# A change to a kernel

A Trainium2 kernel in raw Bass. Each change is traced through the code before it is run; then its result is given, and at the end why.

## The inputs

From the reference program:

~~~python
D_MODEL = 1024
BATCH = 1
SEQ = 256
DEPTH = 1
GRID_W = 64
CTX_LEN = 256
HGRN_HEADS = 4
HGRN_DK = 128
HGRN_DV = 128
HGRN_WIDTH = HGRN_HEADS * HGRN_DK
HGRN_CHUNK = 64
SGU_GROUPS = 4
SGU_CHUNK = 128
SGU_WIDTH = 512
SGU_GROUP_DIM = SGU_WIDTH // SGU_GROUPS
ROWS_PER_SGU_CHUNK = SGU_CHUNK // GRID_W
N_EXPERTS = 16
EXPERT_FF = 2048
CAPACITY_FACTOR = 2
N_MOD = 6
EPS = 1e-6
IN_COLS = 5 * HGRN_WIDTH + 2 * SGU_WIDTH + 2 * D_MODEL
GLA_HEADS = 4
GLA_DK = 128
GLA_DV = 256
GLA_KW = GLA_HEADS * GLA_DK
GLA_VW = GLA_HEADS * GLA_DV
GATE_RANK = 16
GATE_NORMALIZER = 16.0
GLA_CHUNK = 64
CONV_WIDTH = 1024
CONV_GROUPS = 8
CONV_K = 3
PLE_DIM = 256
SPLITS = [GLA_KW, GLA_KW, GLA_VW, GLA_VW, GATE_RANK,
          CONV_WIDTH, CONV_WIDTH, CONV_WIDTH, CONV_WIDTH,
          D_MODEL, D_MODEL]
IN_COLS_2 = sum(SPLITS)
_drawn_inputs = setup_inputs
def setup_inputs(seed=0):
    out = dict(first_inputs(seed))
    for name, value in second_inputs(seed + 1).items():
        if name != "x":
            out[name + "_2"] = value
    return out
def setup_inputs(seed=0):
    import zlib
    import numpy as np
    out = dict(_drawn_inputs(seed))
    spreads = {}
    factors = {'ctx': 7.957,
     'c_ctx': 7.812,
     'norm_ffn_w': 3.087,
     'hgrn_lb_logits': 6.969,
     'hgrn_norm_w': 5.081,
     'sgu_norm_w': 5.005,
     'sgu_b': 5.274,
     'b_merge_2': 8.0,
     'b_gk_2': 8.0,
     'gla_norm_g_2': 4.485,
     'norm_ple_g_2': 22.341}
    for name, (base, spread) in spreads.items():
        noise = np.random.default_rng([zlib.crc32(name.encode()), seed]).standard_normal(out[name].shape)
        drawn = base * np.exp(spread * noise) if base else spread * noise
        out[name] = __import__('jax').numpy.asarray(drawn.astype(out[name].dtype))
    for name, factor in factors.items():
        out[name] = (out[name] * factor).astype(out[name].dtype)
    return out
~~~

## The kernel

This version passes the check below. Parts that the changes do not touch are left out, as marked.

~~~python
from contextlib import ExitStack
import numpy as np
import concourse.bass as bass
from concourse import mybir
F32 = mybir.dt.float32
U8 = mybir.dt.uint8
FR = mybir.dt.float32r
ALU = mybir.AluOpType
ACT = mybir.ActivationFunctionType
AX = mybir.AxisListType.X
T = 256
D = 1024
# ... lines 13 to 18 left out
VEC = dict(c=16, ada_b=48, nmix=8, nffn=8, lb=16, hgn=4, sgn=4, fnw=8, nm2=8, bm2=16, bgk=4, gng=2,
# ... lines 20 to 33 left out
    def at(self, *event):
        return self.sem, self.value[event] if self.counted else self.step
# ... lines 36 to 43 left out
def program(nc, a, out):
    ctx = ExitStack()
    with ctx:
# ... lines 47 to 54 left out
        def put(name, n, at=None, dtype=F32):
# ... lines 56 to 60 left out
        def both(name, n, at=None):
# ... lines 62 to 68 left out
        B = [ctx.enter_context(nc.psum_tensor(f"B{i}", [128, 512], F32))[:, :] for i in range(8)]
        slots_at = pos[0]
        slots, slots_r = zip(*[both(f"wslot{i}", SLOT) for i in range(BASE)])
        slots, slots_r = list(slots), list(slots_r)
        XX = v8(put("x", 2048))
        vec = put("vec", VN)
        ones = put("ones", 128)
        ident = put("ident", 128)
        iot = put("iota", 32)
        cms = put("masks", 288)
        msk = cms.bitcast(U8).rearrange("p (s i) -> p s i", s=9)
        csil_at = pos[0]
        csil = put("csil", 256).rearrange("p (k r) -> p k r", k=8)
        mod = put("mod", 96).rearrange("p (m r) -> p m r", r=2)
        swm = put("swm", 16).rearrange("p (k r) -> p k r", r=2)
        swf = put("swf", 8)
        lbv_at = pos[0]
        lbv = put("lbv", 32)
        ctmp = put("ctmp", 64)
        wr = put("wr", 128).rearrange("p (k n) -> p k n", k=8)
        pos[0] += 32
        affk_at = pos[0]
        pos[0] += 64
        zone = pos[0]
        page = lambda i: zone + i * SLOT
        slots += [put(f"xslot{i}", SLOT, page(i)) for i in range(MORE)]
        HTh_at = zone
        HTh = v8(put("hh", 4096, dtype=FR))
        pt_at = pos[0]
        PT0 = put("PT", 2048)
        PT = PT0.rearrange("p (j h i) -> p j h i", j=2, h=4)
        kb, qT = v4(put("kb", 1024)), v4(put("qT", 1024))
        e_at = pos[0]
        EK, EQ = v4(put("EK", 1024)), v4(put("EQ", 1024))
        vx = v2(put("vx", 1024))
        St = put("St", 1024).rearrange("p (d n) -> p d n", d=2)
        HT0, HTl0 = both("h", 4096)
        XC_at = pos[0]
        XC = v8(put("ctx", 2048))
        HT, HTl = v8(HT0), v8(HTl0)
        WH = [put(f"whi{i}", 2048, dtype=FR) for i in range(3)]
        vc0 = put("vc", 1024)
        vc, gT = v2(vc0), v4(vc0)
        wtok_at = pos[0]
        wtok0, MGl0 = both("wtok", 2048)
        wtok, SB = v2(wtok0), v8(wtok0)
        bf0, oTh0 = both("bf", 1024)
        bb0, uTh0 = both("bb", 1024)
        kf0, oTl0 = both("kf", 1024)
        bf, bb, kf, oT = v4(bf0), v4(bb0), v4(kf0), v4(kf0)
        m_at = pos[0]
        MK, MQ = v4(put("MK", 1024)), v4(put("MQ", 1024))
        MGh = v8(put("mgh", 2048, XC_at, FR))
        u_at = pos[0]
        uT0, uTl0 = both("uT", 1024)
        uT = v4(uT0)
        oTh, oTl, uTh, uTl = v4(oTh0), v4(oTl0), v4(uTh0), v4(uTl0)
        svt = v2(put("svt", 1024))
        tmp = [put(f"tmp{i}", 512) for i in range(6)]
        wst = v4(put("wst", 512))
# ... lines 129 to 134 stand in the diff
        pos[0] = page(12)
        wrs, wrb = (put(n_, 128).rearrange("p (k n) -> p k n", k=8) for n_ in ("wrs", "wrb"))
        ffs, ffp, lgb, rsc = put("ffs", 16), put("ffp", 16), put("lgb", 16), put("rsc", 8)
        wrb_sum = put("wrbsum", 16)
        af, wk_ = put("af", 256), put("wk", 256)
        m8, sm = put("m8", 32), put("sm", 64)
        H2k = v2(put("h2k", 2048, page(13)))
        XS = [v8(put(f"xs{i}", 2048, page(14 + i))) for i in range(2)]
        sqn = v8(put("sqn", 2048, page(14)))
        pos[0] = page(16)
        Pm = put("pick", 1024).rearrange("p (i e s) -> p i e s", i=2, e=16)
        PR = put("pr", 256).rearrange("p (i r s) -> p i r s", i=2, r=4)
        Gt = put("gt", 256)
        sgm = put("sgm", 512)
        YE = put("ye", 1024)
        hid, hidT = put("hid", 512), put("hidT", 512)
        assert pos[0] <= page(18)
        pp0 = put("pp", 2048, page(18))
        affk = put("affk", 32, affk_at).rearrange("p (i n) -> p i n", i=2)
        posk = put("posk", 32, affk_at + 32).rearrange("p (i n) -> p i n", i=2)
        gkw0, gkl_ = both("gkw", 128, lbv_at)
        gkh_ = put("gkh", 128, lbv_at + 128, FR)
        WH2 = [put(f"whj{i}", 2048, page(p), FR) for i, p in enumerate((14, 15, 6))]
        YH, YL = v8(put("yh", 2048, page(7), FR)), v8(put("yl", 2048, page(8), FR))
        SQ3 = put("sq3", 2048, page(9))
        vk0 = put("vk", 2048, page(10))
        vk = v2(vk0)
        sqa, sqb = v8(SQ3), v8(vk0)
        pos[0] = page(11)
        rs3, rt3, rr, gkl, wgk, rrc = (put(n_, m) for n_, m in (
            ("rs3", 256), ("rt3", 256), ("rr", 256), ("gkl", 256), ("wgk", 512), ("rrc", 8)))
        HNh = v8(put("hnh", 2048, page(12), FR))
        hn, hnl = both("hn", 2048, page(13))
        c2, c2l = both("c2", 2048, page(0))
        PT2, mg2l = both("PT2", 2048, page(1))
        UU0 = put("UU", 2048, page(2))
        UU, MGh2 = v8(UU0), v8(put("mgh2", 2048, page(2), FR))
        qq = put("qk", 2048, page(3))
        q2, k2 = v4(qq[:, 0:1024]), v4(qq[:, 1024:2048])
        K2_, Q2_ = v4(put("E2k", 1024, page(4))), v4(put("E2q", 1024, page(4) + 1024))
        o2h = v8(put("o2h", 2048, page(4), FR))
        MK2, MQ2 = v4(put("M2k", 1024, page(5))), v4(put("M2q", 1024, page(5) + 1024))
        GC = v8(put("GC", 2048, page(5)))
        GA = v8(put("GA", 2048, page(9)))
        C2h = v8(put("c2h", 2048, page(7), FR))
        o2_, o2l = both("o2", 2048, page(8))
        pos[0] = page(16)
        tp2 = [put(f"tp{i}", 512) for i in range(6)]
        b2 = v4(put("b2", 1024))
        HN, C2, o2, MG2 = v8(hn), v8(c2), v8(o2_), v8(PT2)
        HNl, C2l, o2l, MGl2 = v8(hnl), v8(c2l), v8(o2l), v8(mg2l)
        PTv = PT2.rearrange("p (j h i) -> p j h i", j=2, h=4)
        def vc_(name, i=0, n=1):
            return vec[:, VOFF[name] + i:VOFF[name] + i + n]
        lb = lambda d, h: lbv[:, 4 * d + h:4 * d + h + 1]
        olb = lambda d, h: lbv[:, 8 + 4 * d + h:9 + 4 * d + h]
        one = ones[:, 0:1]
        onr = one.broadcast_to([128, 256])
        def split(x, s):
            return x.rearrange("p h (n w t) -> p (h n) w t", w=2, t=s)
        TILES, NO = [], {}
# ... lines 196 to 206 left out
        for key, c0, count in (("Q", 0, 2), ("F", 512, 2), ("B", 1024, 2), ("V", 1536, 2), ("SV", 3072, 2), ("U", 2560, 2),
# ... lines 208 to 240 left out
        ada_row = lambda q: tmp[3 + q] if q else tmp[2]
# ... lines 242 to 275 left out
        UNIT_BANK = {key: (2, 3, 6, 7)[(u + 1) % 4] if u < second_at else (2, 3, 7, 6)[(u - second_at) % 4] for u, key in enumerate(units)}
        B_of = {key: B[b] for key, b in UNIT_BANK.items()}
        last_bank = lambda j: B_of["wpg", 3] if j == 0 else B[0]
# ... lines 279 to 289 left out
        a_step, a_hi, a_left, a_sig, a_h, a_lvl, a_norm, a_moe = (signal(n) for n in (
            "act_step", "act_hi", "act_left_bank", "act_sigmoid", "act_h", "act_level", "act_norm", "act_moe"))
        v_step, v_left, v_clamp, v_h, v_lvl, v_kq, v_keep, v_mid, v_x, v_moe, v_lo = (signal(n) for n in (
            "dve_step", "dve_left_bank", "dve_clamped", "dve_h", "dve_level", "dve_operands", "dve_scores_kept",
            "dve_mid", "dve_x", "dve_moe", "dve_lo"))
        g_lvl, g_misc = (signal(n) for n in ("pool_level", "pool_misc"))
        def sync(e):
# ... lines 297 to 322 left out
            e.wait_ge(*g_misc.at("masks"))
# ... lines 324 to 389 left out
                    e.wait_ge(*p_exp.at("tile", max(i for i in range(24 * NE) if tile_page(i) == APART)))
                else:
                    e.wait_ge(*p_proj.at("tile", n - BASE))
                weights(n)
                if n == SECOND + BASE - 1:
                    e.wait_ge(*p_exp.at("tile", last_tile(zpair(10))))
                    e.dma_start(wgk[0:16, :], a["w_gk2"]).then_inc(*l_gk())
            for c in range(4):
                e.wait_ge(*v_x.at("final", 2 * c + 1))
                e.dma_start(out.rearrange("(k p) t -> p k t", p=128)[:, 2 * c:2 * c + 2, :], MG2[:, 2 * c:2 * c + 2, :]).then_inc(*stored())
            e.wait_ge(*stored.now())
        def scalar(e):
            e.dma_start(vec, a["vec"]).then_inc(*l_vec())
            e.preload_act_table_set("natural_log_exp_and_others")
            def hi(n):
                e.wait_ge(*tile_at(n))
                if SECOND <= n < SECOND + 3:
                    e.wait_ge(*p_exp.at("tile", 24 * NE - 9))
                elif n >= 3:
                    e.wait_ge(*p_proj.at("tile", n - 3))
                e.activation(hi_(n), raw(n), ACT.Copy).then_inc(*a_hi(n))
            def rstd(dst, src, n, *key):
                e.activation(dst, src, ACT.Ln, bias=vc_("eps"), scale=1.0 / n).then_inc(*a_left(*key))
                e.wait_ge(*a_left.now())
                e.activation(dst, dst, ACT.Exp, scale=-0.5).then_inc(*a_norm(*key))
            def sigmoid(x, *key):
                e.wait_ge(*v_clamp.at(*key))
                e.activation(x, x, ACT.Exp, scale=-1.0).then_inc(*a_step())
                e.wait_ge(*a_step.now())
                e.activation(x, x, ACT.Ln, bias=one).then_inc(*a_step())
                e.wait_ge(*a_step.now())
                e.activation(x, x, ACT.Exp, scale=-1.0).then_inc(*a_sig(*key))
            cv = vc_("c", 0, 16)
            e.wait_ge(*l_vec.at())
            e.activation(ctmp[:, 0:16], cv, ACT.Exp, scale=-1.0).then_inc(*a_step("c"))
            e.wait_ge(*v_step.at("lb"))
            e.activation(ctmp[:, 24:40], ctmp[:, 0:16], ACT.Exp).then_inc(*a_step("lb"))
            for which, src, load, (lo, hi_b) in ((1, XX, l_x, (MK, MQ)), (0, XC, l_c, (EK, EQ))):
                e.wait_ge(*load.at())
                e.activation(lo, src[:, 0:4, :], ACT.Square).then_inc(*a_step())
                e.activation(hi_b, src[:, 4:8, :], ACT.Square).then_inc(*a_step("squares", which))
            e.wait_ge(*p_sum.at("mix"))
            rstd(tmp[0], B[7], D, "mix")
            hi(0)
            def rounded_h(which, k):
                r = slice(256 - 256 * which, 512 - 256 * which)
                e.wait_ge(*v_h.at("normed", which, k))
                e.activation(HTh[:, k, r], HT[:, k, r], ACT.Identity, bias=mod[:, k, which:which + 1], scale=swm[:, k, which:which + 1]).then_inc(*a_h(which, k))
            e.wait_ge(*v_step.at("swm"))
            for k in range(8):
                rounded_h(0, k)
                if k < 4:
                    r = slice(256, 512)
                    e.activation(HT[:, k, r], HT[:, k, r], ACT.Identity, bias=mod[:, k, 0:1], scale=swm[:, k, 0:1]).then_inc(*a_h("h", k))
            hi(1)
            for k in range(8):
# ... lines 446 to 462 stand in the diff
                    e.activation(f[:, 0:256], cu[:, 0:256], ACT.Exp, bias=last, scale=-1.0).then_inc(*a_h("decay", d, h))
                    if h % 2 and i < 8:
                        hi(NO["FB"[d], h // 2] + 3)
            def elements(li):
                if LEVELS[li] == 0:
                    return
                K0, Q0 = ((EK, EQ), (MK, MQ))[li % 2]
                if LEVELS[li] == 1:
                    kf_, kb_, K_, Q_ = split(kf, 1), split(kb, 1), split(K0, 1), split(Q0, 1)
                    e.wait_ge(*p_score.at(li - 2, 1))
                    e.activation(K_[:, :, 0, :], kf_[:, :, 0, :], ACT.Copy).then_inc(*a_step())
                    e.activation(K_[:, :, 1, :], kb_[:, :, 1, :], ACT.Copy).then_inc(*a_lvl("k", li))
                    e.activation(Q_[:, :, 1, :], kf_[:, :, 1, :], ACT.Identity, bias=one, scale=-1.0).then_inc(*a_step())
                    e.activation(Q_[:, :, 0, :], kb_[:, :, 0, :], ACT.Identity, bias=one, scale=-1.0).then_inc(*a_lvl("q", li))
                    return
                e.wait_ge(*v_lvl.at(li))
                e.activation(K0, K0, ACT.Exp).then_inc(*a_lvl("k", li))
                e.wait_ge(*(v_lvl.at("q", 1) if li == 1 else g_lvl.at(li)))
                e.activation(Q0, Q0, ACT.Exp).then_inc(*a_lvl("q", li))
            def values(which):
                for i in which:
                    e.wait_ge(*p_proj.at("v", i))
                    e.activation((vc, vx)[i // 2][:, i % 2, :], B_of["v", i], ACT.Copy).then_inc(*a_left("v", i))
            def states():
                for d in range(2):
                    for i in range(2):
                        e.wait_ge(*p_misc.at("wtok", d, i))
                        e.activation(wtok[:, i, 512 * d:512 * d + 512], B[4 + i], ACT.Copy).then_inc(*a_left("wtok", d, i))
                for d in range(2):
                    e.wait_ge(*p_misc.at("state", d))
                    e.activation(St[:, d, :], B[6 + d], ACT.Copy).then_inc(*a_left("state", d))
            def gelu_square(ps, n, flip, *key):
                e.wait_ge(*p_proj.at(*key))
                e.wait_ge(*(v_left.at(*GELU_BEFORE[key]) if key in GELU_BEFORE else v_mid.at("w", 1, 3)))
                e.activation(tmp[flip][:, 0:n], ps, ACT.Square).then_inc(*a_step(*key))
            def sigmoid_scaled(x, *key):
                e.wait_ge(*v_clamp.at(*key))
                e.activation(x, x, ACT.Exp, scale=-GELU_C * 0.044715).then_inc(*a_step())
                e.wait_ge(*a_step.now())
                e.activation(x, x, ACT.Ln, bias=one).then_inc(*a_step())
                e.wait_ge(*a_step.now())
                e.activation(x, x, ACT.Exp, scale=-1.0).then_inc(*a_sig(*key))
            def work(li):
                if li < 2:
                    if li == 1:
                        values((3,))
                        states()
                    hi(NO["V", li] + 3)
                    if li == 0:
                        values(range(3))
                elif li < 4:
                    hh = li - 2
                    for i in range(2):
                        gelu_square(B_of["sv", hh, i][:, 0:256], 256, 2 - 2 * i, "sv", hh, i)
                    hi(NO["SV", hh] + 3)
                    for i in range(2):
                        sigmoid_scaled(tmp[3 - 2 * i][:, 0:256], "sv", hh, i)
                elif li < 6:
                    hh = li - 4
                    gelu_square(B_of["u", hh], 512, 2 - 2 * hh, "u", hh)
                    hi(NO["U", hh] + 3)
                    sigmoid_scaled(tmp[3 - 2 * hh], "u", hh)
                elif li < 8:
                    hh = li - 6
                    hi(NO["G", hh] + 3)
                    sigmoid(pair(gT, hh), "g", hh)
                else:
                    hi(NO["A", 0] + 3)
                    sigmoid(pair(SA, 0), "A", 0)
            def gates(name, i):
                hi(NO[name, i] + 3)
                sigmoid(pair(SA if name == "A" else SB, i), name, i)
            elements(0)
            hi(NO["B", 1] + 3)
            for li in range(9):
                if li < 8:
                    elements(li + 1)
                if li == 8:
                    for bx, ex, name in ((bf, MK, "k"), (bb, MQ, "q")):
                        e.wait_ge(*p_score.at(7, 1))
                        e.activation(ex, bx, ACT.Exp).then_inc(*a_lvl("out", name))
# ... lines 544 to 548 left out
            for h in (1, 3):
                e.wait_ge(*v_left.at("o", h))
                e.activation(tmp[2 + h // 2], pair(oT, h // 2), ACT.Square).then_inc(*a_step("o", h))
            gates("A", 2)
            for h in (1, 3):
                e.wait_ge(*p_sum.at("o", h))
                rstd(tmp[2 + h // 2], B[4 + h // 2], 128, "o", h)
            e.wait_ge(*v_mid.at("oT"))
            e.activation(flat(oTh), flat(oT), ACT.Copy).then_inc(*a_h("oTh"))
            e.wait_ge(*v_mid.at("uT"))
            e.activation(flat(uTh), flat(uT), ACT.Copy).then_inc(*a_h("uTh"))
# ... lines 560 to 562 left out
            for c in range(2):
                hi(NO[("a", c), 0] + 3)
                for half in range(2):
                    k0 = 4 * c + 2 * half
                    e.wait_ge(*v_mid.at("merged", k0))
                    e.activation(MGh[:, k0:k0 + 2, :], MG[:, k0:k0 + 2, :], ACT.Copy).then_inc(*a_h("merged", k0))
                hi(NO[("b", c), 0] + 3)
            hi(NO["wo", 3])
# ... lines 571 to 600 left out
            for x in range(NE):
# ... lines 602 to 605 left out
                sigmoid(sgm, "expert", x)
# ... lines 607 to 611 left out
                if x == NE - 1:
                    e.wait_ge(*l_gw.at())
                    e.activation(gkh_, gkw0, ACT.Copy).then_inc(*a_h("gkw"))
# ... lines 615 to 623 left out
            for k in range(8):
# ... lines 625 to 627 left out
                e.activation(YH[:, k, :], XX[:, k, :], ACT.Identity, scale=swf[:, k:k + 1]).then_inc(*a_h("y", k))
            hi(SECOND + 1)
# ... lines 630 to 633 left out
            hi(SECOND + 2)
# ... lines 635 to 638 left out
            hi(NO["q2", 0] + 3)
            def copy2(name, hh, dst):
                hi(NO[name, hh] + 3)
                e.wait_ge(*p_proj.at(name, hh))
                e.activation(dst, B_of[name, hh], ACT.Copy).then_inc(*a_left(name, hh))
            def values2(hh):
                hi(NO["v2", hh] + 2)
                g = hh // 2
                for i in range(2) if hh % 2 else ():
# ... lines 648 to 650 left out
                    e.activation(vk[:, i, 512 * g:512 * g + 512], B_of["v2", g, i], ACT.Identity, scale=rrc[:, i:i + 1]).then_inc(*a_left("v2", g, i))
# ... lines 652 to 656 left out
            hi(NO["q2", 1] + 3)
            for u in range(2):
# ... lines 659 to 662 left out
                e.activation(aa, aa, ACT.Ln, bias=one).then_inc(*a_h("gate", u))
            hi(NO["k2", 0] + 3)
# ... lines 665 to 668 left out
            for k in range(8):
                e.wait_ge(*v_mid.at("hn", k))
                e.activation(HNh[:, k, :], HN[:, k, :], ACT.Copy).then_inc(*a_h("hn", k))
# ... lines 672 to 677 left out
            hi(NO["v2", 3] + 3)
            for hh in range(4):
                copy2("cc", hh, pair(C2, hh))
            for hh in range(4):
                hi(NO["xo", hh] + 3)
                e.wait_ge(*v_left.at("attend", hh))
                e.activation(tp2[2 + hh], pair(o2, hh), ACT.Square).then_inc(*a_step("att", hh))
            for hh in range(4):
                hi(NO["cb", hh] + 3)
# ... lines 687 to 689 left out
            def rounded(name, hh):
                into, into_h = (C2, C2h) if name == "zc" else (o2, o2h)
                e.wait_ge(*v_mid.at(name, hh))
                e.activation(pair(into_h, hh), pair(into, hh), ACT.Copy).then_inc(*a_h(name, hh))
            for name in ("zc", "zo"):
                for hh in range(4):
                    hi(NO[name, hh] + 3)
                    sigmoid(tp2[hh % 2], name, hh)
                    if (name, hh) != ("zc", 0):
                        rounded(*(("zc", 3) if hh == 0 else (name, hh - 1)))
            for name, buf in (("ga", GA), ("gc", GC)):
                for hh in range(4):
                    hi(NO[name, hh] + 3)
                    sigmoid(pair(buf, hh), name, hh)
                    if (name, hh) == ("ga", 0):
                        rounded("zo", 3)
            for c in range(4):
                for name in ("a2", "c2"):
                    hi(NO[(name, c), 0] + 3)
                e.wait_ge(*v_mid.at("merged2", c))
                e.activation(pair(MGh2, c), pair(MG2, c), ACT.Copy).then_inc(*a_h("merged2", c))
            for c in range(4):
                hi(NO["wo2", c] + 3)
                for k in (2 * c, 2 * c + 1):
# ... lines 714 to 716 left out
                    e.activation(HNh[:, k, :], XX[:, k, :], ACT.Identity, scale=vc_("nple", k)).then_inc(*a_h("h3", k))
# ... lines 718 to 720 left out
            hi(NO["wpg", 0] + 3)
# ... lines 722 to 729 left out
            sigmoid(tp2[0], "ple", 0)
            sigmoid(tp2[1], "ple", 1)
            squares_of(0)
            sigmoid(tp2[0], "ple", 2)
            sigmoid(tp2[4][:, 0:256], "last", 0)
            squares_of(1)
            squares_of(2)
            sigmoid(tp2[5][:, 0:256], "last", 1)
# ... lines 738 to 741 left out
        def vector(e):
# ... lines 743 to 750 left out
            e.wait_ge(*g_misc.at("csil"))
            e.tensor_tensor(csil[:, :, 0:2], k2r(cv), k2r(ctmp[:, 32:48]), ALU.mult).then_inc(*v_step("csil"))
            lg = vc_("lb", 0, 16).rearrange("p (d l h) -> p d l h", d=2, l=2)
# ... lines 754 to 758 left out
            e.tensor_tensor(lt[:, :, 1, :], lg[:, :, 1, :], mx, ALU.subtract).then_inc(*v_step("lb"))
            le = ctmp[:, 24:40].rearrange("p (d l h) -> p d l h", d=2, l=2)
            e.wait_ge(*a_step.at("lb"))
            e.tensor_tensor(mx, le[:, :, 0, :], le[:, :, 1, :], ALU.add).then_inc(*v_step())
            e.wait_ge(*v_step.now())
            e.reciprocal(ctmp[:, 40:48], ctmp[:, 16:24]).then_inc(*v_step())
            e.wait_ge(*v_step.now())
            e.tensor_tensor(dh(lbv[:, 0:8]), le[:, :, 0, :], dh(ctmp[:, 40:48]), ALU.mult).then_inc(*v_step())
            e.wait_ge(*v_step.now())
            e.tensor_scalar(lbv[:, 8:16], lbv[:, 0:8], -1.0, 1.0, ALU.mult, ALU.add).then_inc(*v_step("lbv"))
            for which, (lo, hi_b) in ((1, (MK, MQ)), (0, (EK, EQ))):
                e.wait_ge(*a_step.at("squares", which))
                e.tensor_tensor(lo, lo, hi_b, ALU.add).then_inc(*v_step())
                e.wait_ge(*v_step.now())
                e.tensor_tensor(lo[:, 0:2, :], lo[:, 0:2, :], lo[:, 2:4, :], ALU.add).then_inc(*v_step())
                e.wait_ge(*v_step.now())
                e.tensor_tensor(tmp[1][:, 256 * which:256 * which + 256], lo[:, 0, :], lo[:, 1, :], ALU.add).then_inc(*v_h("squares", which))
            e.wait_ge(*a_norm.at("mix"))
            for which, src in ((0, XX), (1, XC)):
                r = slice(256 - 256 * which, 512 - 256 * which)
                for k in range(8):
                    e.tensor_tensor(HT[:, k, r], src[:, k, :], tmp[0][:, r], ALU.mult).then_inc(*v_h("normed", which, k))
            def ada(q):
                e.wait_ge(*p_ada.at(q, 7))
                e.tensor_copy(ada_row(q), B[0]).then_inc(*v_mid("row", q))
            def ada_rows(q):
                o = mod[:, 16 * q:16 * q + 16, :].rearrange("p (j c) r -> p j c r", j=4)
                i0 = B[1].rearrange("p (c j r) -> p j c r", c=4, j=4)
                bias = vc_("ada_b", 16 * q, 16).rearrange("p (j c o) -> p j c o", j=4, o=1).broadcast_to([128, 4, 4, 2])
                e.wait_ge(*p_ada.at("rows", q))
                for r in range(2):
                    e.tensor_tensor(o[:, :, :, r], i0[:, :, :, r], bias[:, :, :, r], ALU.add).then_inc(*v_mid("mod", q, r))
            ada(0)
            ada_rows(0)
            nb = vc_("nmix", 0, 8).rearrange("p (k o) -> p k o", o=1).broadcast_to([128, 8, 2])
            e.wait_ge(*v_mid.at("mod", 0, 1))
            for r in range(2):
                e.scalar_tensor_tensor(swm[:, :, r], mod[:, 8:16, r], 1.0, nb[:, :, r], ALU.add, ALU.mult).then_inc(*(v_step("swm") if r else v_step()))
            def lo(n):
                e.wait_ge(*a_hi.at(n))
                e.tensor_tensor(lo_(n), raw(n), hi_(n).bitcast(F32), ALU.subtract).then_inc(*v_lo(n))
            def rest_h(which, k, whole):
                r = slice(256 - 256 * which, 512 - 256 * which)
                h = HT[:, k, r]
                if whole:
                    e.wait_ge(*a_h.at(which, k))
                    e.tensor_scalar(h, h, swm[:, k, which:which + 1], mod[:, k, which:which + 1], ALU.mult, ALU.add).then_inc(*v_step())
                    e.wait_ge(*v_step.now())
                else:
                    e.wait_ge(*a_h.at("h", k))
                e.tensor_tensor(HTl[:, k, r], h, HTh[:, k, r].bitcast(F32), ALU.subtract).then_inc(*v_h("lo", which, k))
            e.wait_ge(*v_step.at("swm"))
            for k in range(8):
                if k == 3:
                    lo(0)
                rest_h(0, k, k >= 4)
            lo(1)
            for k in range(8):
                rest_h(1, k, True)
            lo(2)
            def clamp(dst, ps, *key, at=-43.0):
                e.wait_ge(*p_proj.at(*key))
# ... lines 821 to 858 stand in the diff
                if li >= 2:
                    e.wait_ge(*p_score.at(li - 2, 1))
                if li == 0:
                    e.wait_ge(*v_step.at("b", 1, 3))
                    e.wait_ge(*v_left.at("q", 1))
                if s == 0:
                    e.tensor_tensor(K0, kf, kb, ALU.add).then_inc(*v_kq(li))
                    lo(rest)
                    return
                if s == 1:
                    lo(rest)
                    e.wait_ge(*a_lvl.at("q", li))
                    e.tensor_tensor(Q0, qT, Q0, ALU.mult).then_inc(*v_kq(li))
                    return
                n = 1024 // (2 * s)
                F_, B_, K_ = split(bf, s), split(bb, s), split(K0, s)
                rf = F_[:, :, 0, s - 1:s].broadcast_to([128, n, s])
                rb = B_[:, :, 1, 0:1].broadcast_to([128, n, s])
                e.tensor_tensor(K_[:, :, 0, :], rf, F_[:, :, 0, :], ALU.subtract).then_inc(*v_step())
                e.tensor_tensor(K_[:, :, 1, :], rb, B_[:, :, 1, :], ALU.subtract).then_inc(*v_lvl(li))
                if li == 0:
                    s1 = LEVELS[1]
                    F1, B1, Q1 = split(bf, s1), split(bb, s1), split(MQ, s1)
                    n1 = 1024 // (2 * s1)
                    e.tensor_tensor(Q1[:, :, 1, :], F1[:, :, 1, :], F1[:, :, 0, s1 - 1:s1].broadcast_to([128, n1, s1]), ALU.subtract).then_inc(*v_step())
                    e.tensor_tensor(Q1[:, :, 0, :], B1[:, :, 0, :], B1[:, :, 1, 0:1].broadcast_to([128, n1, s1]), ALU.subtract).then_inc(*v_lvl("q", 1))
                if rest is not None:
                    lo(rest)
                e.wait_ge(*a_lvl.at("k", li))
                e.tensor_tensor(K_[:, :, 0, :], split(kf, s)[:, :, 0, :], K_[:, :, 0, :], ALU.mult).then_inc(*v_step())
                e.tensor_tensor(K_[:, :, 1, :], split(kb, s)[:, :, 1, :], K_[:, :, 1, :], ALU.mult).then_inc(*v_step())
                e.wait_ge(*a_lvl.at("q", li))
                e.tensor_tensor(Q0, qT, Q0, ALU.mult).then_inc(*v_kq(li))
            def scores(li):
                s = LEVELS[li]
                for j in range(2):
                    i = 1 - j if s == 128 else j
                    dst = PT[:, j, :, 128 * i:128 * i + 128]
                    src = B[4 + j].rearrange("p (h i) -> p h i", h=4)
                    e.wait_ge(*p_score.at(li, j))
                    if li == 0 and j == 0:
                        e.wait_ge(*g_misc.at("masks"))
                    if li >= 2:
                        e.wait_ge(*v_keep.at(li - 1, j))
                    if s >= 64:
                        e.tensor_copy(dst, src).then_inc(*v_keep(li, j))
                    else:
                        m = msk[:, li - 1, :].rearrange("p (o i) -> p o i", o=1).broadcast_to([128, 4, 128])
                        e.copy_predicated(dst, m, src).then_inc(*v_keep(li, j))
            todo = []
            def flush():
                for f in todo:
                    f()
                todo.clear()
            def gelu(dst, ps, n, flip, *key):
                x1, x2 = tmp[flip][:, 0:n], tmp[flip + 1][:, 0:n]
# ... lines 915 to 918 left out
                def last():
                    e.wait_ge(*a_sig.at(*key))
                    e.tensor_tensor(dst, x2, ps, ALU.mult).then_inc(*v_left(*key))
                todo.append(last)
            def silu(dst, ps, *key):
                clamp(dst, ps, *key)
                def last():
                    e.wait_ge(*a_sig.at(*key))
                    e.tensor_tensor(dst, dst, ps, ALU.mult).then_inc(*v_left(*key))
                todo.append(last)
            def gates(name, i):
                clamp(pair(SA if name == "A" else SB, i), B_of[name, i], name, i)
                if (name, i) != ("A", 0):
                    lo(NO[name, i] + 3)
            def work(li):
                if li < 2:
                    pass
                elif li < 4:
                    for i in range(2):
                        gelu(svt[:, i, 256 * (li - 2):256 * (li - 2) + 256], B_of["sv", li - 2, i][:, 0:256], 256, 2 - 2 * i, "sv", li - 2, i)
                elif li < 6:
                    gelu(pair(uT, li - 4), B_of["u", li - 4], 512, 2 - 2 * (li - 4), "u", li - 4)
                elif li < 8:
                    silu(pair(gT, li - 6), B_of["g", li - 6], "g", li - 6)
# ... lines 943 to 963 left out
            for i in range(2):
                sv = svt[:, i, :]
                e.tensor_tensor(tmp[4], sv, sv, ALU.mult).then_inc(*v_step())
                e.wait_ge(*v_step.now())
                ss = ctmp[:, 4 * i:4 * i + 4]
                e.tensor_reduce(ss, v4(tmp[4]), AX, ALU.add).then_inc(*v_mid("svsum", i))
# ... lines 970 to 976 left out
            for h in (1, 3):
                ov, sq = pair(oT, h // 2), tmp[2 + h // 2]
# ... lines 979 to 985 left out
            for g in range(4):
                pv = B[4 + g // 2][:, 256 * (g % 2):256 * (g % 2) + 256].rearrange("p (i t) -> p i t", i=2)
                bs = bsb[:, g:g + 1, :].broadcast_to([128, 2, 128])
                m = tmp[3][:, 256 * (g % 2):256 * (g % 2) + 256].rearrange("p (i t) -> p i t", i=2)
# ... lines 990 to 997 left out
                e.tensor_tensor(uT[:, g, :], uT[:, g, :], tmp[3][:, 256 * (g % 2):256 * (g % 2) + 256], ALU.mult).then_inc(*(v_mid("uT") if g == 3 else v_step("sgu", g)))
            e.wait_ge(*a_h.at("oTh"))
            e.tensor_tensor(flat(oTl), flat(oT), flat(oTh).bitcast(F32), ALU.subtract).then_inc(*v_h("oT"))
            e.wait_ge(*a_h.at("uTh"))
# ... lines 1002 to 1013 left out
            for c in range(2):
                for which, Gt_, name in ((0, SA, "a"), (1, SB, "b")):
# ... lines 1016 to 1022 left out
                    for half in range(2):
# ... lines 1024 to 1026 left out
                        e.wait_ge(*a_sig.at("AC"[which], k0 // 2))
                        e.tensor_tensor(gv, gv, B_of[name, c, half].rearrange("p (k t) -> p k t", k=2), ALU.mult).then_inc(*v_left(name, c, half))
                        if which:
                            e.wait_ge(*v_left.now())
                            e.tensor_tensor(MG[:, k0:k0 + 2, :], gv, SA[:, k0:k0 + 2, :], ALU.add).then_inc(*v_mid("merged", k0))
                            e.wait_ge(*a_h.at("merged", k0))
                            e.tensor_tensor(MGl[:, k0:k0 + 2, :], MG[:, k0:k0 + 2, :], MGh[:, k0:k0 + 2, :].bitcast(F32), ALU.subtract).then_inc(*v_h("merged", k0))
                lo(NO[("b", c), 0] + 3)
            for db in range(8):
# ... lines 1036 to 1038 left out
                ps = B[7][:, 0:256] if db == 7 else B_of["wo", db // 2][:, 256 * (db % 2):256 * (db % 2) + 256]
# ... lines 1040 to 1075 left out
            e.tensor_tensor_scan(af[0:16, :], ones[0:16, 0:1].broadcast_to([16, 256]), w16, 0.0, ALU.mult, ALU.add).then_inc(*v_step())
# ... lines 1077 to 1101 left out
            def y_lo(k):
                e.wait_ge(*a_h.at("y", k))
                e.scalar_tensor_tensor(YL[:, k, :], XX[:, k, :], swf[:, k:k + 1], YH[:, k, :].bitcast(F32), ALU.mult, ALU.subtract).then_inc(*v_h("y", k))
            for x in range(NE):
# ... lines 1106 to 1109 left out
                e.wait_ge(*a_sig.at("expert", x))
# ... lines 1111 to 1114 left out
                if x == NE - 1:
                    e.wait_ge(*a_h.at("gkw"))
# ... lines 1117 to 1147 left out
            def scaled2(name, hh, dst, scale):
                e.wait_ge(*p_proj.at(name, hh))
                ps = B_of[name, hh].rearrange("p (h t) -> p h t", h=2)
# ... lines 1151 to 1165 left out
            for u in range(2):
                zz, aa = tp2[2 * u], tp2[2 * u + 1]
                e.wait_ge(*a_h.at("gate", u))
                e.scalar_tensor_tensor(aa, zz, 0.0, aa, ALU.min, ALU.subtract).then_inc(*v_step())
                e.wait_ge(*v_step.now())
                for j in range(2):
                    e.tensor_tensor_scan(b2[:, 2 * u + j, :], onr, aa[:, 256 * j:256 * j + 256], 0.0, ALU.mult, ALU.add).then_inc(*v_step("b2", 2 * u + j))
# ... lines 1173 to 1191 left out
            def rest2(k):
                e.wait_ge(*a_h.at("hn", k))
# ... lines 1194 to 1209 left out
            e.wait_ge(*g_misc.at("PT2"))
# ... lines 1211 to 1238 left out
            for hh in range(4):
                e.wait_ge(*p_proj.at("xo", hh))
                e.wait_ge(*a_left.at("cc", hh))
                e.tensor_tensor(UU[:, 2 * hh:2 * hh + 2, :], C2[:, 2 * hh:2 * hh + 2, :], B_of["xo", hh].rearrange("p (h t) -> p h t", h=2), ALU.mult).then_inc(*v_left("xo", hh))
# ... lines 1243 to 1254 left out
            for hh in range(4):
# ... lines 1256 to 1258 left out
                e.tensor_tensor(pair(C2, hh), pair(C2, hh), B_of["cb", hh], ALU.mult).then_inc(*v_left("cb", hh))
# ... lines 1260 to 1271 left out
            def silu2(name, hh):
                x, dst = pair(into_of[name][0], hh), tp2[hh % 2]
                e.wait_ge(*a_sig.at(name, hh))
                e.tensor_tensor(dst, dst, B_of[name, hh], ALU.mult).then_inc(*v_left(name, hh))
# ... lines 1276 to 1279 left out
            def rest_of(name, hh):
                x, x_h, x_l = (pair(y, hh) for y in into_of[name])
                e.wait_ge(*a_h.at(name, hh))
                e.tensor_tensor(x_l, x, x_h.bitcast(F32), ALU.subtract).then_inc(*v_h(name, hh))
            gates2 = [(name, hh) for name in ("zc", "zo") for hh in range(4)]
            for i, (name, hh) in enumerate(gates2):
# ... lines 1286 to 1289 left out
                clamp(tp2[hh % 2], B_of[name, hh], name, hh)
# ... lines 1291 to 1295 left out
            for name, buf, off in (("ga", GA, 0), ("gc", GC, 8)):
                for hh in range(4):
                    e.wait_ge(*p_proj.at(name, hh))
                    for j in range(2):
                        k = 2 * hh + j
                        e.tensor_scalar(buf[:, k, :], B_of[name, hh][:, 256 * j:256 * j + 256], vc_("bm2", off + k), -43.0, ALU.add, ALU.max).then_inc(*v_clamp(name, hh))
# ... lines 1302 to 1306 left out
            for c in range(4):
                for half, name, buf in ((0, "a2", GA), (1, "c2", GC)):
                    e.wait_ge(*p_proj.at(name, c))
                    e.wait_ge(*a_sig.at("ga" if half == 0 else "gc", c))
                    e.tensor_tensor(tp2[4 + half], pair(buf, c), B_of[name, c], ALU.mult).then_inc(*v_left(name, c))
# ... lines 1312 to 1316 left out
                e.wait_ge(*a_h.at("merged2", c))
                e.tensor_tensor(pair(MGl2, c), pair(MG2, c), pair(MGh2, c).bitcast(F32), ALU.subtract).then_inc(*v_h("merged2", c))
                lo(NO[("c2", c), 0] + 3)
            for c in range(4):
                for db in (2 * c, 2 * c + 1):
# ... lines 1322 to 1324 left out
                    e.tensor_tensor(XX[:, db, :], B_of["wo2", c][:, 256 * (db % 2):256 * (db % 2) + 256], XX[:, db, :], ALU.add).then_inc(*v_x("mix2", db))
                for k in (2 * c, 2 * c + 1):
                    e.wait_ge(*a_h.at("h3", k))
# ... lines 1328 to 1338 left out
            def take(c):
# ... lines 1340 to 1343 left out
                e.tensor_tensor(x.rearrange("p (h t) -> p h t", h=2), B_of["wpg", c].rearrange("p (h t) -> p h t", h=2), rs_2, ALU.mult).then_inc(*v_left("ple", c))
                e.wait_ge(*v_left.now())
                e.tensor_scalar(x, x, -43.0, None, ALU.max).then_inc(*v_clamp("ple", c))
            def gated(c):
                x = tp2[c % 2]
                e.wait_ge(*a_sig.at("ple", c))
# ... lines 1350 to 1358 left out
            def gated_block(j):
                x, k = tp2[4 + j][:, 0:256], 6 + j
                e.wait_ge(*a_sig.at("last", j))
# ... lines 1362 to 1384 left out
        def gpsimd(e):
            e.memset(ones, 1.0).then_inc(*g_misc("ones"))
            e.memset(flat(csil), 0.0).then_inc(*g_misc("csil"))
            e.wait_ge(*l_msk.at())
            e.tensor_copy(cms.bitcast(U8), wtok0[:, 0:1152]).then_inc(*g_misc("masks"))
            def elements(li):
# ... lines 1391 to 1395 left out
                F_, B_, Q_ = split(bf, s), split(bb, s), split(Q0, s)
# ... lines 1397 to 1402 left out
                e.tensor_tensor(Q_[:, :, 1, :], F_[:, :, 1, :], rf, ALU.subtract).then_inc(*g_misc())
# ... lines 1404 to 1408 left out
            for x in range(NE):
# ... lines 1410 to 1414 left out
                e.tensor_tensor(PR, Pm[:, :, x:x + 1, :].broadcast_to([128, 2, 4, 32]),
                                affk[:, :, x:x + 1].rearrange("p i (n o) -> p i n o", o=1).broadcast_to([128, 2, 4, 32]), ALU.mult).then_inc(*g_misc("pr", x))
            e.wait_ge(*p_exp.at("tile", last_tile(zpair(0))))
            e.memset(PT2, 0.0).then_inc(*g_misc("PT2"))
        def tensor(e):
# ... lines 1420 to 1448 left out
            def mm3(ps, n, cols, ah, al, kn=8, w_first=True, ready=None):
                wh, wl = kn_(hi_(n), n)[:, :, cols], kn_(lo_(n), n)[:, :, cols]
                e.wait_ge(*a_hi.at(n))
                for k in range(kn):
                    if ready is not None:
                        e.wait_ge(*ready(k))
                    for j, x in enumerate((ah, al)):
# ... lines 1456 to 1471 left out
            for k in range(8):
                ada(0, k)
                if k == 3:
                    e.wait_ge(*v_h.at("squares", 0))
                    e.wait_ge(*g_misc.at("ones"))
                    e.matmul(bank(7), ones, tmp[1], start=True, stop=True).then_inc(*p_sum("mix"))
# ... lines 1478 to 1495 left out
            two("q", 1, NO["Q", 1], hx, hxl, v_left)
            for d in range(2):
                for h in range(4):
                    n = NO["FB"[d], h // 2]
# ... lines 1500 to 1510 left out
            def states():
                e.wait_ge(*v_mid.at("w", 1, 3))
                for d in range(2):
                    for i in range(2):
                        bank(4 + i)
                        for h in range(4):
                            mm = e.transpose(B[4 + i][:, half(h)], wctx[:, 4 * d + h, half(i)], ident)
# ... lines 1518 to 1541 left out
            def wide(n, half_k, t0, ah, al, bank_last, *key):
                ps = B_of[key] if half_k else next_bank(*key)[0]
# ... lines 1544 to 1611 left out
            for h in (1, 3):
                bank(4 + h // 2)
                e.wait_ge(*a_step.at("o", h))
                e.matmul(B[4 + h // 2], ones, tmp[2 + h // 2], start=True, stop=True).then_inc(*p_sum("o", h))
                left[4 + h // 2] = a_left.at("o", h)
            gates("A", 3)
            for g in range(4):
# ... lines 1619 to 1623 left out
                for i in range(2):
                    o0 = 256 * (g % 2) + 128 * i
                    mm = e.matmul(B[4 + g // 2][:, o0:o0 + 128], svt[:, i, half(g)], wst[:, g, :], start=True, stop=True)
# ... lines 1627 to 1640 left out
            e.matmul(B[5][:, 0:16], ones, wrb_sum, start=True, stop=True).then_inc(*p_misc("lgb"))
# ... lines 1642 to 1670 left out
            def squares(k):
                for i in range(2):
                    mm = e.matmul(B[4][:, i:i + 1], sqn[:, k, half(i)], ones[:, 0:1], start=k == 0 and i == 0, stop=k == 7 and i == 1)
# ... lines 1674 to 1816 left out
            for x in range(NE):
                up(x, 0, 0)
                left[0] = v_moe.at("gate", x)
                e.wait_ge(*g_misc.at("pr", x))
# ... lines 1821 to 1836 left out
                for j in range(4):
# ... lines 1838 to 1841 left out
                    for i, part in enumerate(parts):
# ... lines 1843 to 1855 left out
        def second(e, left, bank, next_bank, two, mm3, wide, half, keep_on):
# ... lines 1857 to 1906 left out
            for name, b, sq in (("fn1", 4, sqa), ("fn2", 5, sqb)):
                bank(b)
                e.wait_ge(*v_mid.at("sqa" if b == 4 else "sqb"))
                e.matmul(B[b][:, 0:256], ones, sq[:, 0, :], start=True, stop=True).then_inc(*p_sum(name))
# ... lines 1911 to 1973 left out
            for hh in range(4):
                two("cb", hh, NO["cb", hh], hh_, hl_, v_left)
                if hh < 2:
                    bank(4 + hh)
                    for h in (2 * hh, 2 * hh + 1):
                        e.wait_ge(*v_mid.at("att", h))
                        mm = e.matmul(B[4 + hh][:, 256 * (h % 2):256 * (h % 2) + 256], ones, tp2[2 + h][:, 0:256], start=True, stop=True)
# ... lines 1981 to 2009 left out
            e.matmul(B[4][:, 0:256], ones, sqa[:, 0, :], start=True, stop=True).then_inc(*p_sum("ple"))
# ... lines 2011 to 2021 left out
            e.matmul(B[5][:, 0:256], ones, sqb[:, 0, :], start=True, stop=False)
            keep_on(6, 4)
            for c in (1, 2):
                e.wait_ge(*v_mid.at("fin", c))
                e.matmul(B[5][:, 0:256], ones, sqb[:, 2 * c, :], start=False, stop=False)
            e.wait_ge(*a_step.at("fin", 6))
            e.matmul(B[5][:, 0:256], ones, sqb[:, 6, :], start=False, stop=False)
            keep_on(1, 4)
            e.wait_ge(*a_step.at("fin", 7))
            e.matmul(B[5][:, 0:256], ones, sqb[:, 7, :], start=False, stop=True).then_inc(*p_sum("fin"))
# ... lines 2032 to 2088 left out
~~~

## The check

Each version is built for the chip and then run in the instruction-level simulator with its race detector on. The run must end, and the outputs must be finite and agree with the reference within bounds. A version can fail by a data race, a semaphore race, a deadlock, NaN or inf, wrong values, a read of memory that it has not written, or a refusal by the build. The simulator fills memory that was never written with NaN and refuses most reads of bytes that still belong to an earlier tile.

## Change 1, to the kernel above

~~~diff
--- before.py
+++ after.py
@@ -129,6 +129,7 @@
         bsb = v4(put("bsb", 512))
         assert pos[0] <= TOT
         wctx = SA = XC
+        gate_buf = (tmp[0], tmp[3], wctx[:, 6:8, :].rearrange("p i t -> p (i t)"))
         MG, MGl = SB, v8(MGl0)
         for i, at in enumerate((XC_at, wtok_at, u_at, pt_at, HTh_at, HTh_at + SLOT)):
             slots.append(put(f"aslot{i}", SLOT, at))
@@ -446,17 +447,17 @@
                 rounded_h(1, k)
             hi(2)
             for hh in range(2):
+                hi(NO["Q", hh] + 3)
                 sigmoid(tmp[hh], "q", hh)
-                hi(NO["Q", hh] + 3)
             gate_of = [(d, h) for d in range(2) for h in range(4)]
             for i in range(9):
                 if i:
                     d, h = gate_of[i - 1]
-                    f, lf, cu = tmp[(h % 2) * 3:(h % 2) * 3 + 3]
+                    f, lf, cu = gate_buf[(i - 1) % 3], *tmp[3 * (h % 2) + 1:3 * (h % 2) + 3]
                     e.wait_ge(*v_mid.at("f", d, h))
                     e.activation(lf, f, ACT.Ln).then_inc(*a_h("lf", d, h))
                 if i < 8:
-                    sigmoid(tmp[i % 2 * 3], "f", *gate_of[i])
+                    sigmoid(gate_buf[i % 3], "f", *gate_of[i])
                 if i:
                     e.wait_ge(*v_mid.at("cum", d, h))
                     last = cu[:, 0:1] if d else cu[:, 255:256]
@@ -821,38 +822,48 @@
                 e.tensor_scalar(dst, ps, at, None, ALU.max).then_inc(*v_clamp(*key))
             for hh in range(2):
                 clamp(tmp[hh], B_of["q", hh], "q", hh)
+                lo(NO["Q", hh] + 3)
                 e.wait_ge(*a_sig.at("q", hh))
                 e.tensor_tensor(pair(qT, hh), tmp[hh], B_of["q", hh], ALU.mult).then_inc(*v_left("q", hh))
-                lo(NO["Q", hh] + 3)
             gate_of = [(d, h) for d in range(2) for h in range(4)]
-            for i in range(9):
-                if i:
-                    d, h = gate_of[i - 1]
-                    f, lf, cu = tmp[(h % 2) * 3:(h % 2) * 3 + 3]
-                    kx, bx = (kf, kb)[d], (bf, bb)[d]
-                    st = -1 if d else 1
-                    e.wait_ge(*a_sig.at("f", d, h))
-                    if i == 1:
-                        e.wait_ge(*v_step.at("lbv"))
-                    e.tensor_scalar(f, f, olb(d, h), lb(d, h), ALU.mult, ALU.add).then_inc(*v_mid("f", d, h))
-                if i < 8:
-                    if i >= 2:
-                        e.wait_ge(*v_mid.at("w", *gate_of[i - 2]))
-                    clamp(tmp[i % 2 * 3], B_of["f", gate_of[i][0], gate_of[i][1]], "f", *gate_of[i])
-                if i:
-                    e.wait_ge(*v_mid.at("f", d, h))
-                    e.tensor_scalar(kx[:, h, :], f[:, 256:512], -1.0, 1.0, ALU.mult, ALU.add).then_inc(*v_step())
-                    e.tensor_scalar(cu[:, 256:512], f[:, 0:256], -1.0, 1.0, ALU.mult, ALU.add).then_inc(*v_step("kc", d, h))
-                    e.wait_ge(*a_h.at("lf", d, h))
-                    if i == 1:
-                        e.wait_ge(*g_misc.at("ones"))
-                    e.tensor_tensor_scan(bx[:, h, ::st], onr, lf[:, 256:512][:, ::st], 0.0, ALU.mult, ALU.add).then_inc(*v_step("b", d, h))
-                    e.tensor_tensor_scan(cu[:, 0:256][:, ::st], onr, lf[:, 0:256][:, ::st], 0.0, ALU.mult, ALU.add).then_inc(*v_mid("cum", d, h))
-                    if i in (3, 5, 7):
-                        lo(NO["FB"[gate_of[i - 2][0]], gate_of[i - 2][1] // 2] + 3)
-                    e.wait_ge(*a_h.at("decay", d, h))
-                    e.wait_ge(*v_step.at("kc", d, h))
-                    e.tensor_tensor(wctx[:, 4 * d + h, :], cu[:, 256:512], f[:, 0:256], ALU.mult).then_inc(*v_mid("w", d, h))
+            def gate_clamp(u):
+                if u >= 3:
+                    e.wait_ge(*v_mid.at("w", *gate_of[u - 3]))
+                clamp(gate_buf[u % 3], B_of["f", gate_of[u][0], gate_of[u][1]], "f", *gate_of[u])
+            def gate_state(u):
+                d, h = gate_of[u]
+                f, cu = gate_buf[u % 3], tmp[3 * (h % 2) + 2]
+                e.wait_ge(*a_h.at("decay", d, h))
+                e.wait_ge(*v_step.at("kc", d, h))
+                if u == 6:
+                    e.wait_ge(*v_mid.at("w", 1, 1))
+                e.tensor_tensor(wctx[:, 4 * d + h, :], cu[:, 256:512], f[:, 0:256], ALU.mult).then_inc(*v_mid("w", d, h))
+            gate_clamp(0)
+            for u, (d, h) in enumerate(gate_of):
+                f, lf, cu = gate_buf[u % 3], *tmp[3 * (h % 2) + 1:3 * (h % 2) + 3]
+                kx, bx = (kf, kb)[d], (bf, bb)[d]
+                st = -1 if d else 1
+                e.wait_ge(*a_sig.at("f", d, h))
+                if u == 0:
+                    e.wait_ge(*v_step.at("lbv"))
+                e.tensor_scalar(f, f, olb(d, h), lb(d, h), ALU.mult, ALU.add).then_inc(*v_mid("f", d, h))
+                if u < 7:
+                    gate_clamp(u + 1)
+                e.wait_ge(*v_mid.at("f", d, h))
+                e.tensor_scalar(kx[:, h, :], f[:, 256:512], -1.0, 1.0, ALU.mult, ALU.add).then_inc(*v_step())
+                if u >= 2:
+                    e.wait_ge(*v_mid.at("w", *gate_of[u - 2]))
+                e.tensor_scalar(cu[:, 256:512], f[:, 0:256], -1.0, 1.0, ALU.mult, ALU.add).then_inc(*v_step("kc", d, h))
+                if u:
+                    gate_state(u - 1)
+                e.wait_ge(*a_h.at("lf", d, h))
+                if u == 0:
+                    e.wait_ge(*g_misc.at("ones"))
+                e.tensor_tensor_scan(bx[:, h, ::st], onr, lf[:, 256:512][:, ::st], 0.0, ALU.mult, ALU.add).then_inc(*v_step("b", d, h))
+                e.tensor_tensor_scan(cu[:, 0:256][:, ::st], onr, lf[:, 0:256][:, ::st], 0.0, ALU.mult, ALU.add).then_inc(*v_mid("cum", d, h))
+                if u in (2, 4, 6):
+                    lo(NO["FB"[gate_of[u - 1][0]], gate_of[u - 1][1] // 2] + 3)
+            gate_state(7)
             def elements(li, rest=None):
                 s = LEVELS[li]
                 K0, Q0 = ((EK, EQ), (MK, MQ))[li % 2]
~~~

### Trace

1. The hunks, in order.
- Hunk 1 adds `gate_buf`, three [128,512] fp32 areas: `tmp[0]`, `tmp[3]`, and `wctx[:, 6:8, :]` flattened.
- Hunk 2 (scalar) issues `hi(NO["Q", hh] + 3)` before the q sigmoid. `f` now comes from `gate_buf[(i-1) % 3]`, and the sigmoid of gate i uses `gate_buf[i % 3]`. `lf` and `cu` stay tmp[1], tmp[2] or tmp[4], tmp[5] by parity.
- Hunk 3 (vector) issues `lo(NO["Q", hh] + 3)` before the `a_sig` wait. The gate loop is rewritten with `gate_clamp` three deep and `gate_state(u-1)` deferred into trip u. It touches `v_mid`, `v_step`, `v_clamp`, `v_lo`, bf/bb, kf/kb and wctx.

2. Names and shapes. `XC = v8(put("ctx", 2048))` gives [128,8,256]. Rows 6:8 are contiguous, 2×256 = 512 columns, the same shape as tmp[0]. `tmp` is a list, so `gate_buf[u % 3], *tmp[1:3]` unpacks to three names. No memory is added, and all operands of the gate arithmetic are fp32 SBUF on ScalarE or VectorE, apart from the PSUM source of the clamp as before. This is legal.

3. Buffer assignment by hand, u = 0..7: tmp[0], tmp[3], w67, tmp[0], tmp[3], w67, tmp[0], tmp[3]. `lf`/`cu` alternate tmp[1]/tmp[2] and tmp[4]/tmp[5]. No f buffer overlaps an lf or cu. Within trip u the live buffers are u-1 (state pending), u, and u+1 (being clamped), and these are distinct modulo 3.

4. Is the f buffer free when clamped? In trip u, `gate_clamp(u + 1)` waits for `v_mid.at("w", *gate_of[u-2])` once u+1 >= 3.
- u=2: clamp(3) writes tmp[0] after w(0). `gate_state(0)` ran in trip 1 and itself waited for decay(0), which ScalarE issues after Ln(0).
- u=5: clamp(6) waits for w(3), issued in trip 4.
- u=7: no clamp.
The awaited multiplication always stands earlier on the vector queue, so there is no self-deadlock. The vector reads of `f` for kx and kc also precede w. Closed.

5. First use of w67 at clamp(2), in trip 1, with no w wait. Who last touched ctx rows 6 and 7? The DMA is waited for by ScalarE through `load.at()`. ScalarE's squares then feed `a_step.at("squares", 0)`, which VectorE waits for. The last reader is the vector `v_h("normed", 1, k)`, k = 6, 7. ScalarE's `rounded_h(1, k)` waits for it, and VectorE waits for `a_h.at(1, k)` in `rest_h(1, k, True)` before any gate. The reads have therefore completed.

6. Does w67 collide with the results in wctx? `4*d + h` equals u, so `gate_state(u)` writes row u.
- Gate 2 holds rows 6 and 7, while states 0..2 write rows 0..2.
- Gate 5 is clamped in trip 4 after w(2), when states 0..3 have been issued; states 4 and 5 write rows 4 and 5.
- `gate_state(5)` in trip 6 reads `f[:, 0:256]`, row 6.
- `gate_state(6)` in trip 7 writes row 6 after `if u == 6: e.wait_ge(*v_mid.at("w", 1, 1))`, and gate (1,1) is number 5. This orders the read.
- `gate_state(7)` writes row 7. Its last readers are kx(5), before kc(5) on `v_step`, and Ln(5), before decay(5). Both were waited for in `gate_state(5)`.
Closed by that added wait together with the kc and decay waits.

7. cu and lf reuse. kc(u) writes `cu[:, 256:512]` after `v_mid.at("w", *gate_of[u-2])`. The old occupant's final reader is that w, and decay(u-2) read cu[0:256] before it. For u=0 and 1 there is no predecessor gate. For u=0, tmp[1] becomes lf, written by Ln(0) after `v_mid("f",0,0)`; VectorE issued the q product that read tmp[1] before that. VectorE is strict FIFO, and the f step additionally waits for `a_sig` of a clamp issued after that product. For later u, Ln(u) overwrites lf(u-2), whose scans lead to cum(u-2), and f(u) increments the same `v_mid` later. Closed.

8. Cross-engine order. ScalarE trip i: wait f(i-1), Ln(i-1), sigmoid(i), wait cum(i-1), decay(i-1), perhaps hi. VectorE trip u: wait sig(u), f(u), clamp(u+1), kx, kc, wait decay(u-1), w(u-1), wait lf(u), scans, cum(u).
- u=1: VectorE needs sig(1), which ScalarE gives at i=1 from clamp(1) in trip 0. decay(0) needs cum(0), done in trip 0. lf(1) needs f(1), already issued.
- u=7: decay(6) comes at i=7 and lf(7) at i=8. `gate_state(7)` then waits for decay(7), which needs cum(7) only.
The increments on `v_mid` run f(u), w(u-1), cum(u). ScalarE waits for f then cum in rising order. No cycle.

9. Weight halves inside the gate loop. ScalarE issues hi at i = 2, 4, 6 for the tiles three after those of gates 1, 3, 5. VectorE issues lo at u = 2, 4, 6 with `gate_of[u - 1]`, gates 1, 3, 5, the same tiles. At u=2, `a_hi` needs decay(1), hence cum(1), already issued in trip 1. No cycle. The tile three after B,1's is still split after the gate loop.

10. The Q reorder. Can `hi(3)` ahead of sigmoid("q",0) block? It waits for the tile's load and `p_proj.at("tile", 0)`, the projection for q0. q0 needs tile 0's halves, issued long before. hi(4) waits for tile 1, the q1 unit. From `(2, 3, 6, 7)[(u + 1) % 4]` q0 has bank 3, q1 bank 6, f(0,0) bank 7 and f(0,1) bank 2. Bank 3 is not reused until unit 4, so tiles 0..2 need no release by q0 or q1. The value of BASE is left out; even a load that waited for a tile as late as 2 would be served. `lo(3)` reads raw and hi after `a_hi`, and ScalarE issues hi before its wait on sigmoid("q",0), so VectorE is not stuck. Closed.

11. Removed lines. The `lbv` and `ones` waits reappear at u == 0, before their first uses. The kc, lf and decay waits are all kept. Events named elsewhere, such as `v_step.at("b", 1, 3)` and `v_mid.at("w", 1, 3)`, are still produced, and w(1,3) is still the last of its kind. Thus `gelu_square` and the tensor `states()` still see finished rows and free tmps. The tensor lines for the f projections, 1500 to 1510, are left out; the clamp that empties each bank keeps its event and its relative place.

12. Values. Each gate does the same arithmetic: clamp, sigmoid, affine, Ln, scans, decay and product, with the same slices and direction `st`. The Trainium skill's VectorE page warns that a same-engine read after write needs a semaphore; f→kx has `v_mid` f, and kc→w has its wait.

13. Weighing. No cycle, stale read or unordered overwrite appears. The riskiest new access is `gate_state(6)` writing row 6 while gate 5's f lived there, closed by the wait for `v_mid.at("w", 1, 1)`. The remaining doubt lies in omitted tensor and loading lines. The forecast is a pass.

Verdict before the run: it passes the check (chance of passing: 90 in 100).

### Result

The version passed the check. It also gave the right result on a Trainium2 chip.

## Why change 1 passed

A near version failed with a data race:

~~~text
RaceCondition: Single-core race (core 0)
WRITE(svt_114) without proper synchronization with prior op WRITE(aslot2_125) that updates landed21 to 32, but this WRITE only waited on landed21 >= 16. The prior op is SDMA packets on HWDGE queue of SP (qSPDynamicHW) engines 0,1,2,3,4,5,6,7,8,9,10,11,12,13,14,15 (#20 on engine 0).
Prior Instruction I-240 :  SP DMACopy out=[dt.float32@aslot2_125_set:[[2048, 128], [1, 2048]]] in=[dt.float32@in_ada_w_set+2048:[[6144, 128], [1, 2048]]] queue=qSPDynamicHW mode=Copy oob_is_err=True cce_op=AluOpType.bypass single_packet=False ant_dge_precooked=True  update:S[landed21]+=16
[cut]
~~~

From that version to this one:

~~~diff
--- before.py
+++ after.py
@@ -126,9 +126,9 @@
         svt = v2(put("svt", 1024))
         tmp = [put(f"tmp{i}", 512) for i in range(6)]
-        gate_buf = (tmp[0], tmp[3], svt.rearrange("p i n -> p (i n)")[:, 0:512])
         wst = v4(put("wst", 512))
         bsb = v4(put("bsb", 512))
         assert pos[0] <= TOT
         wctx = SA = XC
+        gate_buf = (tmp[0], tmp[3], wctx[:, 6:8, :].rearrange("p i t -> p (i t)"))
         MG, MGl = SB, v8(MGl0)
         for i, at in enumerate((XC_at, wtok_at, u_at, pt_at, HTh_at, HTh_at + SLOT)):
@@ -836,4 +836,6 @@
                 e.wait_ge(*a_h.at("decay", d, h))
                 e.wait_ge(*v_step.at("kc", d, h))
+                if u == 6:
+                    e.wait_ge(*v_mid.at("w", 1, 1))
                 e.tensor_tensor(wctx[:, 4 * d + h, :], cu[:, 256:512], f[:, 0:256], ALU.mult).then_inc(*v_mid("w", d, h))
             gate_clamp(0)
~~~

The place most easily broken is the third gate buffer, used from `gate_clamp(2)`. The near version put it in the first 512 columns of `svt`, flattened. `uT` takes 1024 columns from `u_at` and `svt` the next 1024, while `aslot2` is placed at `u_at`. The message shows a 2048-column `in_ada_w` load into `aslot2`, raising landed21 to 32, while the `svt` write had waited only for 16. The write is likely the clamp of gate 2; the printed part of the message does not name its instruction. The rule, from the message, is that a write and a load into the same bytes must be ordered; here the write had not waited for the load's full increment.

The passing version moves the buffer to `wctx[:, 6:8, :]`. Those bytes hold ctx, whose reads end before the gates: `rest_h(1, k, True)` waits for `a_h`, which follows `v_h.at("normed", 1, k)`. `aslot0` also overlies them at `XC_at`; the lines that order its loads are left out, and the detector reported nothing.

The new home shares rows with results. Products 0 to 5 write rows 0 to 5. Product 6 writes row 6 only after `e.wait_ge(*v_mid.at("w", 1, 1))`, so gate 5's product has finished reading it. Removing only that wait was not run. In the older kernel `svt` was first written in `gelu`, later; its exact protection against `aslot2` is not printed.

The trace in hindsight. The forecast was right. Steps 5 and 6 decided it: the ctx reads have ended, and the product for row 6 waits for gate 5. Step 6 is false in "when states 0..3 have been issued": `gate_clamp(5)` precedes `gate_state(3)` in trip 4, so only states 0..2 have been, and states 3, 4 and 5 follow, writing rows 3, 4 and 5. The conclusion stands. Step 5 never considered `aslot0` at `XC_at`, the kind of overlay that broke the near version. Step 10 rested on left-out unit order and loading lines. The result settles for the simulator the doubts about omitted tensor and loading lines, and the chip run gave the right values.

To carry over. When a scratch buffer is moved onto memory already in use, list every name placed over those bytes, including weight slots, and check that each DMA load and each later result write is ordered with the new use.
